# A change to a kernel

A Trainium2 kernel in raw Bass. Each change is traced through the code before it is run; then its result is given, and at the end why.

## The inputs

From the reference program:

~~~python
D_MODEL = 1024
BATCH = 1
SEQ = 512
DEPTH = 2
SSM_WIDTH = D_MODEL // 2
SSM_GROUP = 16
SSM_GROUPS = SSM_WIDTH // SSM_GROUP
SSM_STATE = 64
POOL_WIDTH = D_MODEL // 2
POOL_WINDOWS = (2, 4, 8, 16)
POOL_GROUP = POOL_WIDTH // len(POOL_WINDOWS)
HEAD_DIM = 64
N_HEADS = (D_MODEL // 2) // HEAD_DIM
N_KV_HEADS = 2
GQA_GROUP = N_HEADS // N_KV_HEADS
ATTN_WIDTH = N_HEADS * HEAD_DIM
KV_WIDTH = N_KV_HEADS * HEAD_DIM
BRANCH_WIDTH = D_MODEL // 2
N_BRANCH = 3
CMP_BLOCK = 32
CMP_STRIDE = 16
CMP_HIDDEN = 256
SEL_BLOCK = 64
SEL_TOP = 16
WINDOW = 512
Q_BLOCK = 64
ROPE_THETA = 10000.0
FF_HIDDEN = -(-8 * D_MODEL // (3 * 256)) * 256
DEEPNORM_ALPHA = (2 * DEPTH) ** 0.25
DEEPNORM_BETA = (8 * DEPTH) ** -0.25
LN_EPS = 1e-5
NEG = -1e30
IN_SIZES = (SSM_WIDTH, POOL_WIDTH, ATTN_WIDTH) + (KV_WIDTH,) * 6 + (3 * N_HEADS, N_BRANCH * D_MODEL)
IN_WIDTH = sum(IN_SIZES)
IN_OFFSETS = tuple(sum(IN_SIZES[:i + 1]) for i in range(len(IN_SIZES) - 1))
~~~

The reference program's inputs, by name, type and shape:

~~~text
x: float32 [1, 512, 1024]
positions: int32 [1, 512]
w_in: float32 [2, 1024, 5400]
ssm_a_re: float32 [2, 32, 64]
ssm_a_im: float32 [2, 32, 64]
ssm_log_dt: float32 [2, 32]
ssm_b_re: float32 [2, 32, 64, 16]
ssm_b_im: float32 [2, 32, 64, 16]
ssm_c_re: float32 [2, 32, 16, 64]
ssm_c_im: float32 [2, 32, 16, 64]
ssm_d: float32 [2, 512]
ssm_w_glu: float32 [2, 512, 1024]
pool_w: float32 [2, 4, 128, 128]
pool_scale: float32 [2, 512]
cmp_pos: float32 [2, 2, 32, 64]
cmp_w1: float32 [2, 2, 2048, 256]
cmp_b1: float32 [2, 2, 256]
cmp_w2: float32 [2, 2, 256, 64]
w_branch: float32 [2, 3, 512, 1024]
w_out: float32 [2, 1024, 1024]
ln_g: float32 [2, 2, 1024]
ln_b: float32 [2, 2, 1024]
ffn_w_in: float32 [2, 1024, 5632]
ffn_w_out: float32 [2, 2816, 1024]
~~~

## The kernel

This version passes the check below. Parts that the changes do not touch are left out, as marked.

~~~python
import math
from contextlib import ExitStack
import numpy as np
import concourse.bass as bass
from concourse import mybir
D, S, L, P = 1024, 512, 2, 128
KD = D // P
FF = 2816
KF = FF // P
HD, CH, NCMP, CSTR = 64, 256, 31, 16
NP = 32
SG, SC, SN = 32, 16, 64
# ... lines 13 to 30 left out
OQ0 = OB1 + 6
# ... lines 32 to 35 left out
OG = OF + NF
NSLAB = OG + NG
ACT_OUTS = OGL
# ... lines 39 to 55 left out
def build_program(nc, wstream, w1s, smalls, norms, consts, xin, pos, out):
# ... lines 57 to 61 left out
    ADD, SUB, MUL, MAX, MIN = ALU.add, ALU.subtract, ALU.mult, ALU.max, ALU.min
# ... lines 63 to 67 left out
    def place(name, at, shape, dt=f32):
# ... lines 69 to 86 left out
    raw = own("raw", [P, 2, 1024])
# ... lines 88 to 109 left out
    sin_t = own("sin_t", [P, S])
    kv_at = top[0]
    kro = own("kro", [P, 2, S])
    vtok = own("vtok", [P, 2, 4, P])
# ... lines 114 to 118 left out
    vct = own("vct", [2 * NP, P])
# ... lines 120 to 125 left out
    at = big_at + 8192 + 10 * S
# ... lines 127 to 146 left out
    at = big_at + 4096
# ... lines 148 to 152 left out
    at = xf_at
# ... lines 154 to 158 left out
    at = big_at + 8192
# ... lines 160 to 171 left out
    at = ys_at
# ... lines 173 to 181 left out
    at = big_at + 12288
    prob = more("prob", [P, 3, 2, S])
    probt = more("probt", [P, 2, 2, S])
    pct = more("pct", [2 * NP, S])
# ... lines 186 to 188 left out
    qraw_a = place("qraw_a", big_at + 11776, [P, S])
# ... lines 190 to 210 left out
    with ctx:
        ps = ctx.enter_context(nc.psum_tensor("ps", [P, 8, S], f32))
        def sem(name):
            return ctx.enter_context(nc.semaphore(name))
        raw_loaded = [sem("raw_loaded_even"), sem("raw_loaded_odd")]
        hi_ready, lo_ready, slab_done = sem("hi_ready"), sem("lo_ready"), sem("slab_done")
        act_out_freed, dve_out_freed = sem("act_out_freed"), sem("dve_out_freed")
        x_in = [sem("x_in_%d" % g) for g in range(4)]
        x_hi, x_ready = sem("x_hi"), sem("x_ready")
        consts_in, small_in = sem("consts_in"), sem("small_in")
        w1_in = [sem("w1_keys_in"), sem("w1_values_in")]
        rope_arg, rope_done = sem("rope_arg"), sem("rope_done")
        toep_zero = sem("toep_zero")
        qgate_psum, qgate_copied, qgate_tok, qgate_tanh = (sem(n) for n in ("qgate_psum", "qgate_copied", "qgate_tok", "qgate_tanh"))
        krot_psum, krot_done = sem("krot_psum"), sem("krot_done")
        vtok_psum, vtok_ready = sem("vtok_psum"), sem("vtok_ready")
        z_perm, z_ready = sem("z_perm"), sem("z_ready")
        z2_in = [sem("z2_keys_in"), sem("z2_values_in")]
        hid_tok, hid_copied, hid_psum, hid_biased, hid_ready = (
            sem(n) for n in ("hid_tok", "hid_copied", "hid_psum", "hid_biased", "hid_ready"))
        kc_psum, kc_ready = sem("kc_psum"), sem("kc_ready")
        masks_ready = sem("masks_ready")
        gelu_arg, gelu_tanh = sem("gelu_arg"), sem("gelu_tanh")
        dt_ready, angle_ready, sincos_ready = (sem(n) for n in ("dt_ready", "angle_ready", "sincos_ready"))
        lam_ready, eph_ready = (sem(n) for n in ("lam_ready", "eph_ready"))
        u_stored, u8_in = sem("u_stored"), [sem("u8_in_%d" % j) for j in range(4)]
        mats_even_ready, vt_psum, vt_ready, ka_psum, ka_copied, ka_ready, k_stored, k_zeroed = (
            sem(n) for n in ("mats_even_ready", "vt_psum", "vt_ready", "ka_psum", "ka_copied", "ka_ready", "k_stored", "k_zeroed"))
        mats_ready = [mats_even_ready, sem("mats_odd_ready")]
# ... lines 240 to 246 stand in the diff
            sem(n) for n in ("s_psum", "s_max", "s_exp", "s_ratio", "p_first", "p_second", "s_tpsum", "pt_first", "pt_second", "o_psum", "o_hi", "o_ready"))
        pool_ready, mix_psum, mix_hi, mix_ready = sem("pool_ready"), sem("mix_psum"), sem("mix_hi"), sem("mix_ready")
        glu_tanh, glu_raw, glu_hi, glu_ready = sem("glu_tanh"), sem("glu_raw"), sem("glu_hi"), sem("glu_ready")
        mg_tanh, mg_raw, mg_hi, mg_ready = sem("mg_tanh"), sem("mg_raw"), sem("mg_hi"), sem("mg_ready")
        r_ready, rt_psum, stats_done, var_ready, sd_ready, ln_bc, ln_psum, ln_norm, ln_x = (
            sem(n) for n in ("r_ready", "rt_psum", "stats_done", "var_ready", "sd_ready", "ln_bc", "ln_psum", "ln_norm", "ln_x"))
        ff_tanh, ff_raw, ff_hi, ff_ready = sem("ff_tanh"), sem("ff_raw"), sem("ff_hi"), sem("ff_ready")
        r_kept, out_done = sem("r_kept"), sem("out_done")
# ... lines 255 to 260 stand in the diff
            return qraws[j % 2], qsh_b if j else qsh_a, pc_b if j else pc_a
        def smv(name, *shape):
# ... lines 263 to 267 left out
        def cnv(name):
            a, b = CN[name]
            return cn[:, a:b]
# ... lines 271 to 283 left out
        def _(sp):
            with sp.Fori(0, L * NSLAB // 2) as h:
                for s in range(2):
                    sp.wait_ge(lo_ready, h * 2 + (s + 1))
                    sp.dma_start(raw[:, s, :], wstream[ds(h * 2 + s, 1), :, :].rearrange("a p n -> p (a n)"))\
                        .then_inc(raw_loaded[s], 16)
            sp.wait_ge(lo_ready, L * NSLAB + 1)
            sp.dma_start(raw[:, 0, :], wstream[L * NSLAB - 1, :, :]).then_inc(raw_loaded[0], 16)
            for g in range(4):
                sp.wait_ge(ln_x, (2 * L - 1) * 4 + (g + 1))
                sp.dma_start(out[:, 2 * g:2 * g + 2, :], xf[:, 2 * g:2 * g + 2, :]).then_inc(out_done, 16)
            sp.wait_ge(out_done, 64)
        @block.gpsimd
        def _(pool):
# ... lines 298 to 309 left out
            def tt(o, a, b, op):
                return pool.tensor_tensor(o, a, b, op)
            def cmul(orr, oi, ar, ai, br, bi, t1, t2):
                tt(t1, ar, br, MUL)
                tt(t2, ai, bi, MUL)
# ... lines 315 to 321 left out
            with pool.Fori(0, L) as l:
# ... lines 323 to 353 left out
                def load_y(j):
                    wait(y_stored, l * 64 + (16 * j + 16))
                    if j:
# ... lines 357 to 373 stand in the diff
                src = upool
                for k in range(4):
# ... lines 376 to 381 left out
                for g in range(4):
                    w = 2 << g
                    v = (pla, plb)[g % 2][:, g, :]
                    ic = cnv("icnt")[:, 16 * g:16 * g + w]
# ... lines 386 to 391 left out
                shift_q(3)
        @block.tensor
        def _(pe):
            def products(bank, slot, blocks, hi, lo, first=True, last=True):
                for i, (blk, k) in enumerate(blocks):
                    wh = whi[:, slot, blk * P:blk * P + P]
                    wl = wlo[:, slot, blk * P:blk * P + P]
                    pe.matmul(ps[:, bank, :], wh, hi[:, k, :], start=first and i == 0, stop=False)
                    pe.matmul(ps[:, bank, :], wh, lo[:, k, :], start=False, stop=False)
                    m = pe.matmul(ps[:, bank, :], wl, hi[:, k, :], start=False, stop=last and i == len(blocks) - 1)
                return m
            def x_slab(h, c, bank, freed, o, x_before=None):
                pe.wait_ge(lo_ready, h * 2 + (c + 3))
                pe.wait_ge(freed, o)
                for k in range(KD):
                    if x_before is not None and k % 2 == 0:
                        pe.wait_ge(x_ready, x_before + (k // 2 + 1))
# ... lines 409 to 415 stand in the diff
                do = l * DVE_OUTS
                with pe.Fori(0, NA1 // 2) as i:
                    for c in range(2):
                        pe.wait_ge(dve_out_freed, do + 4)
                        x_slab(hl_ + i, c, c, act_out_freed, ao + i * 2 + (c + 1), l * 8 if c == 0 else None)
# ... lines 421 to 426 left out
                for i in (2, 0, 1):
                    pe.wait_ge(act_out_freed, ao + 2 + 3)
                    pe.matmul(ps[:, 4 + i, :], cnv("rot"), pa[:, i, :], start=True, stop=True).then_inc(krot_psum, 1)
                pe.wait_ge(act_out_freed, ao + 2 + 6)
                for v in range(2):
                    for t in range(4):
                        m = pe.transpose(ps[:, 2 + v, P * t:P * t + P], pa[:, 4 + v, P * t:P * t + P], ident)
                    m.then_inc(vtok_psum, 1)
                def a2_slab(i):
                    x_slab(hl_ + (OA2 + i - i % 2) // 2, i % 2, i % 2, act_out_freed, ao + OA2 + (i + 1))
# ... lines 437 to 452 left out
                def s5_mats(b, j):
                    if j:
                        pe.wait_ge(ka_copied, b)
# ... lines 456 to 516 left out
                for h in range(2):
                    for m2 in range(2):
                        m = pe.matmul(ps[NP * h:NP * h + NCMP, 7, 0:HD], hgt[:, 2 + m2, NCMP * h:NCMP * h + NCMP], w2[:, 2 + m2, :],
# ... lines 520 to 524 left out
                for j in range(3):
                    s5_outputs(l * 4 + j, j)
                    s5_states(l * 4 + j + 1, j + 1)
                    b1_slab(2 * j + 2)
                    if j < 2:
# ... lines 530 to 536 stand in the diff
                    m.then_inc(cs_psum, 1)
# ... lines 538 to 544 stand in the diff
                    q = att_bufs(j)[0]
                    n = P * (t + 1)
                    for kv in range(2):
                        rows = slice(64 * kv, 64 * kv + 64)
                        pe.matmul(ps[:, sbank(i) + kv, 0:n], q[rows, P * t:P * t + P], kro[rows, br, 0:n], start=True, stop=False)
                    for kv in range(2):
                        m = pe.matmul(ps[:, sbank(i) + kv, P * t:n], identb[:, :], dmaskb[:, :], start=False, stop=True)
                    m.then_inc(s_psum, 1)
                def turned(i):
                    t = i % 8 // 2
                    pe.wait_ge(p_first, l * 32 + (i + 1))
# ... lines 556 to 576 stand in the diff
                    if part == 0:
                        pe.wait_ge(lo_ready, l * NSLAB + (n + 3))
                        pe.wait_ge(act_out_freed, ao + (n + 2))
                    m = products(6, n % 2, [(k, k) for k in range(4 * part, 4 * part + 4)], xh, xl, part == 0, part == 1)
                    if part == 1:
                        m.then_inc(slab_done, 1)
# ... lines 583 to 590 stand in the diff
                pe.wait_ge(y8_ready, l * 4 + 5)
                half_slab(OQ0 + 2, 0)
                half_slab(OQ0 + 2, 1)
# ... lines 594 to 616 stand in the diff
                for g in range(4):
                    if g == 3:
                        pe.wait_ge(o_ready, l * 4 + 5)
                    if g == 2:
                        pe.wait_ge(act_out_freed, ao + ACT_OUTS + 2)
# ... lines 622 to 625 left out
                with pe.Fori(0, NGL // 2) as i:
                    h = hl_ + OGL // 2 + i
                    pe.wait_ge(ys_ready, l * 4 + 4)
                    pe.wait_ge(act_out_freed, ao + ACT_OUTS + 2)
                    for c in range(2):
                        pe.wait_ge(lo_ready, h * 2 + (c + 3))
# ... lines 632 to 634 left out
                with pe.Fori(0, 2) as i:
                    pe.wait_ge(glu_ready, l * 4 + 4)
                    pe.wait_ge(mix_ready, l * 4 + 5)
                    for c in range(10):
# ... lines 639 to 641 left out
                        bank = (0, 2, 0, 1, 2)[q]
# ... lines 643 to 645 left out
                        pe.wait_ge(lo_ready, h * 2 + (c + 3))
# ... lines 647 to 652 left out
                        products(bank + 1, c % 2, four_up, hi, lo).then_inc(slab_done, 1)
# ... lines 654 to 665 left out
                for c in range(NO):
                    pe.wait_ge(lo_ready, (hl_ + OO // 2) * 2 + (c + 3))
# ... lines 668 to 681 left out
                def two_outputs(i, first=False):
                    for o in range(2):
                        for q in range(3):
                            c = 3 * o + q
                            pe.wait_ge(lo_ready, (hl_ + OG // 2 + i * 3) * 2 + (c + 3))
# ... lines 687 to 701 left out
        def _(act):
            def split_hi(h, c):
                act.wait_ge(raw_loaded[c % 2], (h + (c // 2 + 1)) * 16)
                act.wait_ge(slab_done, h * 2 + (c + 1))
                act.activation(whi[:, c % 2, :], raw[:, c % 2, :], ACT.Copy).then_inc(hi_ready, 1)
# ... lines 707 to 721 left out
            for g in range(4):
                act.wait_ge(x_in[g], 16)
                act.activation(xh[:, 2 * g:2 * g + 2, :], xf[:, 2 * g:2 * g + 2, :], ACT.Copy).then_inc(x_hi, 1)
                if g == 0:
                    split_hi(0, 0)
            act.wait_ge(rope_arg, 1)
            act.activation(sin_t[:, :], sin_t[:, :], ACT.Sin)
            act.activation(cos_t[:, :], cos_t[:, :], ACT.Sin).then_inc(rope_done, 1)
            with act.Fori(0, L) as l:
                hl_ = l * (NSLAB // 2)
                ao = l * ACT_OUTS
                def a1_split(i):
                    split_hi(hl_ + i // 2, i % 2 + 1)
                def a1_out(i):
                    slab_out(hl_ + i // 2, i % 2)
                    act.activation(pa[:, i, :], ps[:, i % 2, :], ACT.Copy).then_inc(act_out_freed, 1)
                a1_split(0)
                act.wait_ge(small_in, l * 16 + 16)
                act.activation(st[:, 0, :], smv("ldt"), ACT.Exp).then_inc(dt_ready, 1)
                a1_out(0)
                a1_split(1)
                a1_out(1)
                a1_split(2)
# ... lines 745 to 749 left out
                for i in range(2, NA1):
                    a1_out(i)
                    if i < NA1 - 1:
                        a1_split(i + 1)
# ... lines 754 to 759 left out
                act.activation(gqt[:, :], ps[:, 7, :], ACT.Copy).then_inc(qgate_copied, 1)
# ... lines 761 to 766 left out
                def a2_out(i):
# ... lines 768 to 771 left out
                    x.then_inc(act_out_freed, 1)
                def store_u(i):
                    act.wait_ge(act_out_freed, ao + 2 + (OA2 + i + 1))
# ... lines 775 to 778 left out
                def s5_mats(b):
# ... lines 780 to 786 left out
                    x.then_inc(ka_copied, 1)
# ... lines 788 to 829 left out
                def u_out(i, n, bank):
                    slab_out(hl_, n)
                    act.activation(upool[:, i, :], ps[:, bank, :], ACT.Copy).then_inc(act_out_freed, 1)
                def gate_out(g, n, bank):
                    slab_out(hl_, n)
                    act.activation(gates[:, g, :], ps[:, bank, :], ACT.Tanh, scale=0.5).then_inc(act_out_freed, 1)
                def query_out(j, n, bank):
                    slab_out(hl_, n)
                    act.activation(att_bufs(j)[0][:, :], ps[:, bank, :], ACT.Copy, scale=SCALE).then_inc(act_out_freed, 1)
# ... lines 839 to 882 left out
                def compressed_exp(j):
                    act.wait_ge(cs_shift, l * 4 + (j + 1))
                    pc = att_bufs(j)[2]
                    act.activation(pc[:, :, :, :], pc[:, :, :, :], ACT.Exp).then_inc(cs_exp, 1)
                def exps(i):
                    n = P * (i % 8 // 2 + 1)
                    act.wait_ge(s_max, l * 32 + (i + 1))
                    for kv in range(2):
                        x = act.activation(prob[:, i % 3, kv, 0:n], ps[:, sbank(i) + kv, 0:n], ACT.Exp,
                                           bias=tiny[:, 28 + 8 * (i % 3) + kv:29 + 8 * (i % 3) + kv],
                                           accum_out=tiny[:, 30 + 8 * (i % 3) + kv:31 + 8 * (i % 3) + kv])
                    x.then_inc(s_exp, 1)
                def scale(i):
                    n = P * (i % 8 // 2 + 1)
                    act.wait_ge(s_ratio, l * 32 + (i + 1))
                    act.activation(prob[:, i % 3, 0, 0:n], prob[:, i % 3, 0, 0:n], ACT.Copy, scale=tiny[:, 52 + 2 * (i % 3):53 + 2 * (i % 3)])\
                       .then_inc(p_first, 1)
                def heads_out(j):
                    act.wait_ge(o_psum, l * 4 + (j + 1))
                    act.activation(nsh[:, j, :], ps[:, 7, :], ACT.Copy).then_inc(o_hi, 1)
                compressed_exp(0)
# ... lines 904 to 906 left out
                gate_out(3, OQ0 + 2, 6)
                act.wait_ge(y_stored, l * 64 + 64)
                for i in range(32):
                    j, u = i // 8, i % 8
# ... lines 911 to 922 stand in the diff
                        split_hi(hl_, n + 1 + (1 if j == 3 and u == 0 else 0))
                    if i < 30:
                        exps(i + 2)
                    if u == 1:
                        if j < 3:
# ... lines 928 to 941 stand in the diff
                    act.activation(plh[:, g, :], ps[:, 4 + g, :], ACT.Copy, scale=smv("psc")[:, g:g + 1]).then_inc(mix_hi, 1)
                with act.Fori(0, NGL // 2) as i:
                    h = hl_ + OGL // 2 + i
                    for c in range(2):
                        split_hi(h, c + 1)
# ... lines 947 to 949 left out
                        act.activation(glh[:, ds(i * 2 + c, 1), :].rearrange("p a n -> p (a n)"), gv[:, :], ACT.Copy, scale=0.5).then_inc(glu_hi, 1)
                with act.Fori(0, 2) as i:
                    for c in range(10):
                        h = hl_ + OC // 2 + i * 5
                        split_hi(h, c + 1)
# ... lines 955 to 958 left out
                        if c in (5, 9):
                            pr = 0 if c == 5 else 1
                            act.wait_ge(mg_raw, l * 4 + i * 2 + (pr + 1))
                            act.activation(mgh[:, ds(i * 4 + 2 * pr, 2), :], acc[:, :, :], ACT.Copy, scale=0.5).then_inc(mg_hi, 1)
                for c in range(NO):
                    split_hi(hl_ + OO // 2, c + 1)
                ln_part(r1, l, 0, l * 2)
                with act.Fori(0, NF // 4) as i:
                    h = hl_ + OF // 2 + i * 2
                    for c in range(4):
                        split_hi(h, c + 1)
# ... lines 970 to 972 left out
                        else:
                            act.wait_ge(ff_raw, l * KF + i * 2 + (c // 2 + 1))
                            act.activation(hh[:, ds(i * 2 + c // 2, 1), :].rearrange("p a n -> p (a n)"), fb[:, c // 2, :], ACT.Copy, scale=0.5)\
                               .then_inc(ff_hi, 1)
                with act.Fori(0, 4) as i:
                    h = hl_ + OG // 2 + i * 3
                    for o in range(2):
                        for q in range(3):
                            split_hi(h, 3 * o + q + 1)
                        act.wait_ge(r_ready, l * 16 + 8 + i * 2 + (o + 1))
                        act.activation(xf[:, ds(i * 2 + o, 1), :].rearrange("p a n -> p (a n)"), rst[:, o, :], ACT.Copy).then_inc(r_kept, 1)
                ln_part(xf, l, 1, l * 2 + 1)
        @block.vector
        def _(dve):
            def split_lo(h, c):
                dve.wait_ge(hi_ready, h * 2 + (c + 1))
                dve.tensor_tensor(wlo[:, c % 2, :], raw[:, c % 2, :], whi[:, c % 2, :].bitcast(f32), SUB).then_inc(lo_ready, 1)
            def slab_out(h, c):
                dve.wait_ge(slab_done, h * 2 + (c + 3))
            def tt(o, a, b, op):
                return dve.tensor_tensor(o, a, b, op)
            def cmul(orr, oi, ar, ai, br, bi, t1, t2, conj=False, neg_i=False):
                tt(t1, ar, br, MUL)
                tt(t2, ai, bi, MUL)
                dve.drain()
                tt(orr, t1, t2, ADD if conj else SUB)
                dve.drain()
                tt(t1, ar, bi, MUL)
                tt(t2, ai, br, MUL)
                dve.drain()
                if neg_i:
                    return dve.scalar_tensor_tensor(oi, t1, -1.0, t2, MUL, SUB)
                return tt(oi, t1, t2, SUB if conj else ADD)
            def cmul4(orr, oi, ar, ai, br, bi, t, conj=False, taken=None):
                tt(t[0], ar, br, MUL)
# ... lines 1008 to 1036 left out
            def residual(dst, m, bank, x_m):
                dve.scalar_tensor_tensor(dst, xh[:, x_m, :].bitcast(f32), ALPHA, ps[:, bank, :], MUL, ADD).then_inc(dve_out_freed, 1)
# ... lines 1039 to 1066 left out
            dve.memset(tiny[:, 0:1], 0.0).then_inc(lo_ready, 2)
            dve.memset(tiny[:, 1:2], 0.0).then_inc(slab_done, 2)
            dve.memset(tiny[:, 2:3], 0.0).then_inc(act_out_freed, 2)
            dve.memset(tiny[:, 3:4], 0.0).then_inc(dve_out_freed, 4)
            dve.memset(tiny[:, 4:5], 0.0).then_inc(stats_done, 2)
            dve.memset(tiny[:, 5:6], 0.0).then_inc(o_ready, 1)
            dve.memset(tiny[:, 6:7], 0.0).then_inc(mix_ready, 1)
            dve.memset(tiny[:, 7:8], 0.0).then_inc(y8_ready, 1)
            dve.memset(tiny[:, 8:9], 0.0).then_inc(q_ready, 1)
            dve.memset(tiny[:, 9:10], 0.0).then_inc(mg_tanh, 1)
            def rotations():
                dve.wait_ge(consts_in, 48)
                dve.tensor_copy(kro[:, 1, :], kro[:, 0, :].bitcast(i32))
                dve.drain()
                dve.tensor_scalar(sin_t[:, :], kro[:, 1, :], cnv("inv"), None, MUL)
                dve.drain()
                to_phase(sin_t[:, :], cos_t[:, :], kro[:, 1, :])
                dve.tensor_scalar(sin_t[:, :], sin_t[:, :], cnv("sgn"), None, MUL).then_inc(rope_arg, 1)
                dve.tensor_copy(identb[:, :], cnv("ident")).then_inc(masks_ready, 1)
                dve.tensor_copy(dmaskb[:, :], cnv("dmask")).then_inc(masks_ready, 1)
                dve.memset(kct[:, :], 0.0)
                dve.memset(vct[:, :], 0.0)
            for g in range(4):
                dve.wait_ge(x_hi, g + 1)
                v = slice(2 * g, 2 * g + 2)
# ... lines 1092 to 1099 stand in the diff
                def a1_lo(i):
                    split_lo(hl_ + i // 2, i % 2 + 1)
                a1_lo(0)
                dve.wait_ge(dt_ready, l + 1)
                are, aim = smv("are"), smv("aim")
                tt(st[:, 1, :], are, st[:, 0, :], MUL)
                tt(st[:, 2, :], aim, st[:, 0, :], MUL)
                dve.drain()
                to_phase(st[:, 2, :], st[:, 3, :], st[:, 4, :]).then_inc(angle_ready, 1)
                a1_lo(1)
                a1_lo(2)
                dve.memset(hst[:, :, :, 0:1], 0.0)
                a1_lo(3)
                a1_lo(4)
# ... lines 1114 to 1125 left out
                dve.wait_ge(act_out_freed, ao + 2 + 4)
# ... lines 1127 to 1145 left out
                def input_mats(b, j):
                    dve.drain()
                    if j > 1:
                        dve.wait_ge(ka_psum, b - 1)
                    if j == 1:
                        dve.wait_ge(hid_tok, l + 1)
                    vmat, bch = vmats[j % 2], bchs[j % 2]
                    t1, t2 = ta[:, 0:64].rearrange("p (g c) -> p g c", g=4), tb[:, 0:64].rearrange("p (g c) -> p g c", g=4)
                    cmul(bch[:, 0, :, :], bch[:, 1, :, :], bc(coef[:, 0, 4 * j:4 * j + 4], 2, SC), bc(coef[:, 1, 4 * j:4 * j + 4], 2, SC),
                         par_c("bre", j), par_c("bim", j), t1, t2)
                    dve.drain()
                    t1, t2 = ta[:, 0:512].rearrange(v4, g=4, c=SC), tb[:, 0:512].rearrange(v4, g=4, c=SC)
                    cmul(vmat[:, 0, :, :].rearrange("p g (t c) -> p g t c", c=SC), vmat[:, 1, :, :].rearrange("p g (t c) -> p g t c", c=SC),
                         over(lam, 0, 8, j), over(lam, 1, 8, j), taps(bch[:, 0, :, :], 8), taps(bch[:, 1, :, :], 8), t1, t2)
                def output_mats(b, j):
                    dve.drain()
                    if j > 1:
                        dve.wait_ge(y_psum, b - 1)
                    wmat = wmats[j % 2]
                    t1, t2 = ta[:, :].rearrange(v4, g=4, c=SC), tb[:, :].rearrange(v4, g=4, c=SC)
                    cmul(wmat[:, 0, :, :].rearrange("p g (t c) -> p g t c", c=SC), wmat[:, 1, :, :].rearrange("p g (t c) -> p g t c", c=SC),
                         over(lam, 0, 9, j), over(lam, 1, 9, j), taps(par_c("cre", j), 9), taps(par_c("cim", j), 9), t1, t2, neg_i=True)\
                        .then_inc(mats_ready[j % 2], 1)
                def skips(j):
                    tt(skip[:, :, :], bc(cnv("ident")[0:SC, 0:SC], 1, 8), bc(smv("dsk")[0:SC, 8 * j:8 * j + 8], 2, SC), MUL)
                    dve.drain()
                def add_skip(b):
                    dve.wait_ge(ka_copied, b + 1)
                    tt(kam[:, :, 0:SC], kam[:, :, 0:SC], skip[:, :, :], ADD).then_inc(ka_ready, 1)
                a2_lo(0)
                input_mats(l * 4, 0)
# ... lines 1177 to 1185 left out
                a2_lo(2)
                output_mats(l * 4, 0)
# ... lines 1188 to 1193 stand in the diff
                    g4 = slice(4 * j, 4 * j + 4)
                    dve.drain()
# ... lines 1196 to 1211 left out
                    cmul4(hst[:, 0, :, 1:NCH + 1], hst[:, 1, :, 1:NCH + 1], eph[:, 0, g4, :], eph[:, 1, g4, :], gsc[:, 0, :, :], gsc[:, 1, :, :],
                          [x.rearrange(v3, g=4) for x in temps]).then_inc(h_ready, 1)
# ... lines 1214 to 1220 stand in the diff
                    dve.tensor_scalar(kct[rows, NP * h:NP * h + NCMP], ps[rows, 6, 0:NCMP], 0.5, None, MUL)
                for h in range(2):
                    rows = slice(NP * h, NP * h + NCMP)
# ... lines 1224 to 1230 stand in the diff
                skips(1)
                add_skip(l * 4 + 1)
                output_mats(l * 4 + 2, 2)
                for j in range(3):
                    scan(l * 4 + j + 1, j + 1)
                    b1_lo(2 * j + 4)
                    if j == 0:
                        input_mats(l * 4 + 3, 3)
                    if j == 1:
                        output_mats(l * 4 + 3, 3)
                    if j < 2:
                        b1_lo(2 * j + 5)
                        skips(j + 2)
# ... lines 1244 to 1252 stand in the diff
                def per_column(x):
                    return x.rearrange("p (t v) -> p t v", v=2).unsqueeze(3).to_broadcast([P, 4, 2, NP])
                def over_heads(name):
                    return cnv(name).rearrange("p (t n) -> p t n", n=NP).unsqueeze(2).to_broadcast([P, 4, 2, NP])
                def compressed_in(j, bank):
                    dve.wait_ge(cs_psum, l * 4 + (j + 1))
                    pc = att_bufs(j)[2]
                    tt(pc[:, :, :, :], ps[:, bank, 0:8 * NP].rearrange("p (t v n) -> p t v n", v=2, n=NP), over_heads("cadd"), ADD).then_inc(cs_taken, 1)
                def compressed_shift(j):
                    pc = att_bufs(j)[2]
                    dve.drain()
                    dve.tensor_reduce(mc, pc[:, :, :, :].rearrange("p t v n -> p (t v) n"), AX.X, MAX)
                    dve.drain()
                    tt(pc[:, :, :, :], pc[:, :, :, :], per_column(mc), SUB).then_inc(cs_shift, 1)
                def compressed_scale(j):
                    pc = att_bufs(j)[2]
                    dve.wait_ge(cs_exp, l * 4 + (j + 1))
                    dve.tensor_reduce(sc, pc[:, :, :, :].rearrange("p t v n -> p (t v) n"), AX.X, ADD)
                    dve.drain()
                    dve.reciprocal(sc, sc)
                    dve.drain()
                    tt(al.rearrange("p (t v) -> p t v", v=2), sc.rearrange("p (t v) -> p t v", v=2), gq[:, :, 6 * j:6 * j + 4:3], MUL)
                    dve.drain()
                    tt(pc[:, :, :, :], pc[:, :, :, :], per_column(al), MUL)
                    dve.drain()
                    tt(pc[:, :, :, :], pc[:, :, :, :], over_heads("c01"), MUL).then_inc(cs_ready, 1)
# ... lines 1279 to 1283 left out
                def scale(i):
                    j, t, br = i // 8, i % 8 // 2, i % 2
# ... lines 1286 to 1290 left out
                    tt(rat, rat, gq[:, t, 6 * j + 1 + br:6 * j + 5 + br:3], MUL).then_inc(s_ratio, 1)
                    dve.drain()
                    dve.tensor_scalar(prob[:, i % 3, 1, 0:n], prob[:, i % 3, 1, 0:n], rat[:, 1:2], None, MUL).then_inc(p_second, 1)
                def heads_low(j):
                    dve.wait_ge(o_hi, l * 4 + (j + 1))
                    tt(nsl[:, j, :], ps[:, 7, :], nsh[:, j, :].bitcast(f32), SUB).then_inc(o_ready, 1)
# ... lines 1297 to 1307 left out
                def gelu_low(j):
                    dve.wait_ge(ys_hi, l * 4 + (j + 1))
# ... lines 1310 to 1316 stand in the diff
                max_part(1)
                scale(0)
                compressed_scale(0)
# ... lines 1320 to 1338 stand in the diff
                    if u == 3:
# ... lines 1340 to 1349 stand in the diff
                    dve.scalar_tensor_tensor(pll[:, g, :], ps[:, 4 + g, :], smv("psc")[:, g:g + 1], plh[:, g, :].bitcast(f32), MUL, SUB)\
                       .then_inc(mix_ready, 1)
                with dve.Fori(0, NGL // 2) as i:
                    h = hl_ + OGL // 2 + i
                    for c in range(2):
                        split_lo(h, c + 1)
# ... lines 1356 to 1363 left out
                with dve.Fori(0, 2) as i:
                    h = hl_ + OC // 2 + i * 5
# ... lines 1366 to 1424 left out
                def two_outputs(i, first=False):
                    h = hl_ + OG // 2 + i * 3
                    for o in range(2):
                        split_lo(h, 3 * o + 1)
# ... lines 1429 to 1432 left out
                        split_lo(h, 3 * o + 2)
                        split_lo(h, 3 * o + 3)
# ... lines 1435 to 1443 left out
                with dve.Fori(0, 3) as i:
                    two_outputs(i + 1)
                dve.wait_ge(r_kept, l * 8 + 8)
                stats_of(l * 16 + 15, 7, 1)
                ln_part(xf, l * 2 + 1)
def packed(v):
    f = np.float32
    w_in, w_br = v["w_in"], v["w_branch"]
    heads = np.concatenate([np.r_[h * HD:(h + 1) * HD] for j in range(4) for h in (j, j + 4)])
    stream = np.zeros((L, NSLAB, P, 8, P), f)
    def chunks(w, cols):
        return w[:, cols].reshape(-1, P, len(cols)).transpose(1, 0, 2)
    for l in range(L):
        n = 0
        def put(*parts):
            nonlocal n
            at = 0
            for part in parts:
                stream[l, n, :, at:at + part.shape[1], :] = part
                at += part.shape[1]
# ... lines 1464 to 1485 left out
        br = [w_br[l, 0], w_br[l, 1], w_br[l, 2][heads]]
# ... lines 1487 to 1538 left out
    rot = np.zeros((P, P), f)
# ... lines 1540 to 1572 left out
~~~

## The check

Each version is built for the chip and then run in the instruction-level simulator with its race detector on. The run must end, and the outputs must be finite and agree with the reference within bounds. A version can fail by a data race, a semaphore race, a deadlock, NaN or inf, wrong values, a read of memory that it has not written, or a refusal by the build. The simulator fills memory that was never written with NaN and refuses most reads of bytes that still belong to an earlier tile.

## Change 1, to the kernel above

~~~diff
--- before.py
+++ after.py
@@ -240,7 +240,7 @@
         toep_in = [sem("toep_in_even"), sem("toep_in_odd")]
         x_state_psum, x_state_taken, h_ready, y_psum, y8_ready, y_stored, yfm_in = (sem(n) for n in ("x_state_psum", "x_state_taken", "h_ready", "y_psum", "y8_ready", "y_stored", "yfm_in"))
         ygelu_ready, ys_hi, ys_ready = sem("ygelu_ready"), sem("ys_hi"), sem("ys_ready")
-        q_shifted, q_ready = sem("q_shifted"), sem("q_ready")
+        qrot_psum, q_shifted, q_ready = sem("qrot_psum"), sem("q_shifted"), sem("q_ready")
         cs_psum, cs_taken, cs_shift, cs_exp, cs_ready, cs_tpsum, cs_tready = (
             sem(n) for n in ("cs_psum", "cs_taken", "cs_shift", "cs_exp", "cs_ready", "cs_tpsum", "cs_tready"))
         s_psum, s_max, s_exp, s_ratio, p_first, p_second, s_tpsum, pt_first, pt_second, o_psum, o_hi, o_ready = (
@@ -255,6 +255,9 @@
         block = ctx.enter_context(nc.Block())
         def sbank(i):
             return 4 if i % 2 == 0 else 0
+        def turned_at(i, kv):
+            n = P * (i % 8 // 2 + 1)
+            return (2, n * kv) if n <= S // 2 else (2 + kv, 0)
         def first_slab(j):
             return OAT + 4 * j
         def att_bufs(j):
@@ -357,17 +360,15 @@
                         wait(yfm_in, l * 64 + 16 * j)
                     pool.dma_start(yfm[:, j:j + 1, :].rearrange("p a (t n) -> p (a t) n", n=NCH), scr_y[j].rearrange("c t g n -> g (c t) n")).then_inc(yfm_in, 16)
                 def shift_q(j):
-                    slab = OQ0 if j == 0 else first_slab(j - 1)
+                    slab = first_slab(j - 1)
                     wait(act_out_freed, l * ACT_OUTS + 2 + (slab + 1))
                     q, q_shift, _ = att_bufs(j)
                     for a in range(0, P, HD):
                         h = HD // 2
                         pool.dma_start(q_shift[a:a + h, :], q[a + h:a + HD, :]).then_inc(q_shifted, 16)
                         pool.dma_start(q_shift[a + h:a + HD, :], q[a:a + h, :]).then_inc(q_shifted, 16)
-                for j in range(3):
+                for j in range(4):
                     load_y(j)
-                shift_q(0)
-                load_y(3)
                 shift_q(1)
                 shift_q(2)
                 wait(o_ready, l * 4 + 2)
@@ -409,7 +410,6 @@
                     m = products(bank, c % 2, [(k, k)], xh, xl, k == 0, k == KD - 1)
                 m.then_inc(slab_done, 1)
             ident = cnv("ident")
-            pe.wait_ge(masks_ready, 2)
             with pe.Fori(0, L) as l:
                 hl_ = l * (NSLAB // 2)
                 ao = l * ACT_OUTS
@@ -530,7 +530,6 @@
                         b1_slab(2 * j + 3)
                         s5_mats(l * 4 + j + 2, j + 2)
                 def compressed_scores(j, bank):
-                    pe.wait_ge(q_ready, l * 4 + (j + 2))
                     q = att_bufs(j)[0]
                     for t in range(4):
                         m = pe.matmul(ps[:, bank, 2 * NP * t:2 * NP * t + 2 * NP], q[:, P * t:P * t + P], kct[:, :], start=True, stop=True)
@@ -538,7 +537,7 @@
                 def compressed_turned(j):
                     pc = att_bufs(j)[2]
                     for t in range(4):
-                        m = pe.transpose(ps[0:2 * NP, 6, P * t:P * t + P], pc[:, t, :, :].rearrange("p v n -> p (v n)"), ident)
+                        m = pe.transpose(ps[0:2 * NP, 3, P * t:P * t + P], pc[:, t, :, :].rearrange("p v n -> p (v n)"), ident)
                     m.then_inc(cs_tpsum, 1)
                 def scores(i):
                     j, t, br = i // 8, i % 8 // 2, i % 2
@@ -556,21 +555,25 @@
                     pe.wait_ge(p_second, l * 32 + (i + 1))
                     for k in range(t + 1):
                         for kv in range(2):
-                            m = pe.transpose(ps[:, 2 + kv, P * k:P * k + P], prob[:, i % 3, kv, P * k:P * k + P], ident)
+                            bank, at = turned_at(i, kv)
+                            m = pe.transpose(ps[:, bank, at + P * k:at + P * k + P], prob[:, i % 3, kv, P * k:P * k + P], ident)
                     m.then_inc(s_tpsum, 1)
                 def weighted(i):
                     j, t, br = i // 8, i % 8 // 2, i % 2
-                    if br == 0:
-                        if t == 0:
-                            pe.wait_ge(o_ready, l * 4 + (j + 1))
-                            pe.wait_ge(cs_tready, l * 4 + (j + 1))
-                        pe.matmul(ps[:, 7, P * t:P * t + P], vct[:, :], pct[:, P * t:P * t + P], start=True, stop=False)
+                    if i % 8 == 0:
+                        pe.wait_ge(o_ready, l * 4 + (j + 1))
                     pe.wait_ge(pt_first, l * 32 + (i + 1))
                     pe.wait_ge(pt_second, l * 32 + (i + 1))
                     for k in range(t + 1):
                         for kv in range(2):
-                            m = pe.matmul(ps[64 * kv:64 * kv + 64, 7, P * t:P * t + P], vtok[:, br, k, 64 * kv:64 * kv + 64],
-                                          probt[:, i % 2, kv, P * k:P * k + P], start=False, stop=br == 1 and k == t)
+                            pe.matmul(ps[64 * kv:64 * kv + 64, 7, P * t:P * t + P], vtok[:, br, k, 64 * kv:64 * kv + 64],
+                                      probt[:, i % 2, kv, P * k:P * k + P], start=i % 8 == 0 and k == 0, stop=False)
+                    if i % 8 == 3:
+                        pe.wait_ge(cs_tready, l * 4 + (j + 1))
+                    if br and t:
+                        for t2 in range(t) if t == 1 else ():
+                            pe.matmul(ps[:, 7, P * t2:P * t2 + P], vct[:, :], pct[:, P * t2:P * t2 + P], start=False, stop=True)
+                        m = pe.matmul(ps[:, 7, P * t:P * t + P], vct[:, :], pct[:, P * t:P * t + P], start=False, stop=True)
                     if i % 8 == 7:
                         m.then_inc(o_psum, 1)
                 def half_slab(n, part):
@@ -583,8 +586,13 @@
                 pe.wait_ge(lo_ready, l * NSLAB + (OQ0 + 4))
                 pe.wait_ge(vt_ready, l * 4 + 4)
                 products(4, (OQ0 + 1) % 2, [(k, k) for k in range(KD)], xh, xl).then_inc(slab_done, 1)
+                pe.wait_ge(ka_copied, l * 4 + 4)
+                pe.wait_ge(act_out_freed, ao + 2 + (OQ0 + 1))
+                pe.matmul(ps[:, 2, :], cnv("rot"), qraw_a[:, :], start=True, stop=True).then_inc(qrot_psum, 1)
                 s5_outputs(l * 4 + 3, 3)
-                compressed_scores(0, 2)
+                pe.wait_ge(masks_ready, 2)
+                pe.wait_ge(q_ready, l * 4 + 2)
+                compressed_scores(0, 3)
                 pe.wait_ge(act_out_freed, ao + (OQ0 + 4))
                 scores(0)
                 scores(1)
@@ -594,23 +602,19 @@
                 for i in range(32):
                     j, u = i // 8, i % 8
                     n = first_slab(j) + u // 2 - (1 if j == 3 else 0)
-                    if u == 0:
-                        pe.wait_ge(act_out_freed, ao + 2 + first_slab(j))
-                        pe.wait_ge(cs_ready, l * 4 + (j + 1))
                     if u == 6 and j < 3:
-                        pe.wait_ge(act_out_freed, ao + 2 + n)
-                        compressed_scores(j + 1, 6)
+                        pe.wait_ge(q_ready, l * 4 + (j + 3))
                     turned(i)
-                    if u == 0:
-                        compressed_turned(j)
+                    if u == 0 and j:
+                        compressed_scores(j, 3)
                     if i < 30:
                         scores(i + 2)
-                    if u == 0:
-                        pe.wait_ge(cs_tready, l * 4 + (j + 1))
-                    if u == 6 and j < 3:
-                        pe.wait_ge(cs_taken, l * 4 + (j + 2))
+                    if u == 2:
+                        pe.wait_ge(cs_ready, l * 4 + (j + 1))
                     if j < 3 or u > 1:
                         half_slab(n, u % 2)
+                    if u == 2:
+                        compressed_turned(j)
                     weighted(i)
                 wp = smv("wpool", 4, P)
                 pe.wait_ge(pool_ready, l + 1)
@@ -911,12 +915,10 @@
                     b = l * 4 + j
                     n = first_slab(j) + u // 2 - (1 if j == 3 else 0)
                     act.wait_ge(s_tpsum, l * 32 + (i + 1))
-                    act.activation(probt[:, i % 2, 0, 0:P * (u // 2 + 1)], ps[:, 2, 0:P * (u // 2 + 1)], ACT.Copy).then_inc(pt_first, 1)
-                    if u == 0:
-                        act.wait_ge(cs_tpsum, b + 1)
-                        act.activation(pct[:, :], ps[0:2 * NP, 6, :], ACT.Copy).then_inc(cs_tready, 1)
-                        if j:
-                            heads_out(j - 1)
+                    bank, at = turned_at(i, 0)
+                    act.activation(probt[:, i % 2, 0, 0:P * (u // 2 + 1)], ps[:, bank, at:at + P * (u // 2 + 1)], ACT.Copy).then_inc(pt_first, 1)
+                    if u == 0 and j:
+                        heads_out(j - 1)
                     if i < 31:
                         scale(i + 1)
                     if u % 2 == 0 and not (j == 3 and u == 2):
@@ -928,14 +930,16 @@
                             query_out(j + 1, n, 6)
                         act.wait_ge(gelu_arg, l * 5 + j + 2)
                         act.activation(ygt[:, :], ygt[:, :], ACT.Tanh, scale=GELU_B).then_inc(gelu_tanh, 1)
+                    if u == 0 and j:
+                        compressed_exp(j)
                     if u == 2:
+                        act.wait_ge(cs_tpsum, b + 1)
+                        act.activation(pct[:, :], ps[0:2 * NP, 3, :], ACT.Copy).then_inc(cs_tready, 1)
                         act.wait_ge(ygelu_ready, b + 1)
                         act.activation(ysh[:, j, :].rearrange("p (n t) -> p n t", t=TAP), ygt[:, :].rearrange("p (t n) -> p n t", n=NCH), ACT.Copy, scale=0.5)\
                            .then_inc(ys_hi, 1)
                     if u in (3, 5, 7):
                         gate_out(3 * j + 4 + u // 2 - 1, n, 6)
-                    if u == 7 and j < 3:
-                        compressed_exp(j + 1)
                 heads_out(3)
                 for g in range(4):
                     act.wait_ge(mix_psum, l * 4 + (g + 1))
@@ -1092,8 +1096,7 @@
                 tt(xl[:, v, :], xf[:, v, :], xh[:, v, :].bitcast(f32), SUB).then_inc(x_ready, 1)
                 if g == 0:
                     split_lo(0, 0)
-                if g == 1:
-                    rotations()
+            rotations()
             with dve.Fori(0, L) as l:
                 hl_ = l * (NSLAB // 2)
                 ao = l * ACT_OUTS
@@ -1188,6 +1191,7 @@
                 a2_lo(3)
                 skips(0)
                 add_skip(l * 4)
+                input_mats(l * 4 + 1, 1)
                 def b1_lo(i):
                     split_lo(hl_ + OB1 // 2, i)
                 def scan(b, j):
@@ -1214,7 +1218,7 @@
                 b1_lo(1)
                 dve.wait_ge(hid_biased, l + 1)
                 gelu(hid[:, :, :], hgt[:, :, :], l * 5).then_inc(hid_ready, 1)
-                input_mats(l * 4 + 1, 1)
+                output_mats(l * 4 + 1, 1)
                 dve.wait_ge(kc_psum, l + 1)
                 for h in range(2):
                     rows = slice(HD * h, HD * h + HD)
@@ -1224,7 +1228,6 @@
                     x = dve.tensor_scalar(vct[rows, HD * h:HD * h + HD], ps[rows, 7, 0:HD], 0.5, None, MUL)
                 x.then_inc(kc_ready, 1)
                 b1_lo(2)
-                output_mats(l * 4 + 1, 1)
                 scan(l * 4, 0)
                 b1_lo(3)
                 input_mats(l * 4 + 2, 2)
@@ -1244,9 +1247,12 @@
                         add_skip(l * 4 + j + 2)
                 def rope(j):
                     q, q_shift, _ = att_bufs(j)
-                    dve.wait_ge(q_shifted, l * 256 + (64 * j + 64))
+                    if j == 0:
+                        dve.wait_ge(qrot_psum, l + 1)
+                    else:
+                        dve.wait_ge(q_shifted, l * 192 + 64 * j)
                     tt(qt1[:, :], q[:, :], cos_t[:, :], MUL)
-                    tt(q_shift[:, :], q_shift[:, :], sin_t[:, :], MUL)
+                    tt(q_shift[:, :], q_shift[:, :] if j else ps[:, 2, :], sin_t[:, :], MUL)
                     dve.drain()
                     tt(q[:, :], qt1[:, :], q_shift[:, :], ADD).then_inc(q_ready, 1)
                 mc, sc, al = tiny[:, 0:8], tiny[:, 8:16], tiny[:, 16:24]
@@ -1310,7 +1316,7 @@
                     dve.scalar_tensor_tensor(ysl[:, j, :].rearrange("p (n t) -> p n t", t=TAP), ygt[:, :].rearrange("p (t n) -> p n t", n=NCH), 0.5,
                                              ysh[:, j, :].rearrange("p (n t) -> p n t", t=TAP).bitcast(f32), MUL, SUB).then_inc(ys_ready, 1)
                 rope(0)
-                compressed_in(0, 2)
+                compressed_in(0, 3)
                 compressed_shift(0)
                 max_part(0)
                 split_lo(hl_, OQ0 + 3)
@@ -1320,19 +1326,22 @@
                 for i in range(32):
                     j, u = i // 8, i % 8
                     n = first_slab(j) + u // 2 - (1 if j == 3 else 0)
-                    if u == 6 and j < 3:
-                        compressed_in(j + 1, 6)
+                    bank, at = turned_at(i, 1)
                     dve.wait_ge(s_tpsum, l * 32 + (i + 1))
-                    dve.tensor_copy(probt[:, i % 2, 1, 0:P * (u // 2 + 1)], ps[:, 3, 0:P * (u // 2 + 1)]).then_inc(pt_second, 1)
+                    dve.tensor_copy(probt[:, i % 2, 1, 0:P * (u // 2 + 1)], ps[:, bank, at:at + P * (u // 2 + 1)]).then_inc(pt_second, 1)
                     if i < 31:
                         scale(i + 1)
                     if i < 30:
                         max_part(i + 2)
                     if u == 0 and j:
                         heads_low(j - 1)
+                        compressed_in(j, 3)
+                        compressed_shift(j)
                     if u % 2 == 0 and not (j == 3 and u == 2):
                         split_lo(hl_, n + 1 + (1 if j == 3 and u == 0 else 0))
                     if u == 1:
+                        if j:
+                            compressed_scale(j)
                         gelu_in(j)
                     if u == 2:
                         gelu_out(j)
@@ -1340,10 +1349,6 @@
                         gelu_low(j)
                     if u == 4 and j < 3:
                         rope(j + 1)
-                    if u == 6 and j < 3:
-                        compressed_shift(j + 1)
-                    if u == 7 and j < 3:
-                        compressed_scale(j + 1)
                 heads_low(3)
                 for g in range(4):
                     dve.wait_ge(mix_hi, l * 4 + (g + 1))
~~~

### Trace

1. Hunks in order.
- Semaphore `qrot_psum` is added.
- `turned_at` maps a turned block to a PSUM bank and column.
- Pool drops `shift_q(0)`.
- PE's early `masks_ready` wait moves down to just before `compressed_scores(0, 3)`.
- `compressed_scores` loses its own `q_ready` wait, and `compressed_turned` goes from bank 6 to bank 3.
- `turned` uses `turned_at`. `weighted` starts bank 7 with the probability products and adds the compressed product at odd `i`, `t>=1`.
- The prelude adds a rotation matmul into bank 2. The PE loop moves the compressed scores to `u==0` and their transpose to `u==2`.
- ACT and DVE follow those moves: `pct` copy at `u==2`, `compressed_exp` at `u==0`, `compressed_in`/`shift` at `u==0`, `compressed_scale` at `u==1`.
- `rotations()` runs after the x loop.
- `input_mats(...,1)` and `output_mats(...,1)` move earlier.
- `rope(0)` reads bank 2, and the `q_shifted` counts change.

2. `q_shifted`: three calls of `shift_q` per layer, four DMAs of 16 each, give 192. The wait is `l * 192 + 64 * j`: 64, 128, 192, then 256 for l=1, j=1. Could shift 2 start before rope(1) has waited? It waits for the output of `first_slab(1)`, made at j=1, u=1. PE at i=6 has already waited `q_ready` for `l*4+3`, which is rope(1). The counts match and are ordered.

3. rope(0): PE waits `act_out_freed, ao + 2 + (OQ0 + 1)`, so `qraw_a` is written, then multiplies by `rot` into bank 2. DVE waits `qrot_psum, l + 1`. The `tensor_tensor` has one PSUM input, which is legal. Is the sign right? `sin_t` already carries `sgn`. The contents of `rot` and the K rope are left out. K's `krot_psum` path uses the same matrix, which suggests a plain swap, but the printed lines do not show it. `turned(0)` overwrites bank 2 only after PE waited `q_ready, l * 4 + 2`, so rope's read is finished.

4. `masks_ready`: does an earlier PE use of `rot` or `ident` now lack an order with the constants DMA? The rot matmuls wait on ACT outputs. ACT waited `rope_arg` before its loop, and DVE set that after `consts_in, 48`. `identb` and `dmaskb` are read in `scores`, after the moved wait. Closed for the printed uses. ACT reaches `rope_arg` after the x loop and DVE needs only `x_hi`, so the move of `rotations()` makes no cycle.

5. Accumulation in bank 7. i%8=0: t=0, k=0, both kv have start=True. kv 0 writes partitions 0-63 and clears quadrants 0 and 1; kv 1 clears quadrants 2 and 3. The Trainium skill's page on PSUM gives the zero region as the bank by the quadrants written, so neither clears the other. i%8=1 adds on columns 0-127. i%8=2 finds columns 128-255 clear and overwrites, k=1 adds. At i%8=3 the compressed product goes to t2=0 and t=1; at 5 to t=2; at 7 to t=3. Each column block gets it once, with bits set. `m` at i%8=7 is the last matmul, so `o_psum` is sound.

6. Bank 3. For j=1, u=0, the previous reader is DVE's copy for i=7 in bank 3. PE waited `pt_second` for it in `weighted(7)`, then `compressed_scores(1, 3)` writes. DVE reads in `compressed_in(j, 3)`. `compressed_turned(1)` writes at u=2 after `cs_ready, l * 4 + 2`, which follows that read. ACT copies `pct`. `turned(12)` writes bank 3 again; PE waited `cs_tready` at i%8=3 in `weighted(11)`. For j=0 the same order holds, with `compressed_scale(0)` before the loop. `pct` for j=2 is written after `cs_tpsum`, behind `weighted(15)` in PE order. Ordered.

7. Does the new sequence lock? j=1, u=0: PE issues turned, compressed scores, scores(10), half slab, then needs `o_ready`. DVE runs copy, scale(9), max_part(10), `heads_low(0)`, then `compressed_in`. `heads_low` needs ACT's `heads_out(0)`, which needs `o_psum` from `weighted(7)`. ACT's exps(10) needs max_part(10), issued earlier on DVE. `compressed_exp(1)` needs `cs_shift`, which follows. At u=1 DVE scales; at u=2 PE waits `cs_ready` only after `turned` and `scores`. ACT waits `cs_tpsum` after its exps. At u=3 `weighted` waits `cs_tready`. No cycle in the loop.

8. Removed waits around bank 6: compressed scores and turns no longer touch it, and `half_slab` keeps `act_out_freed, ao + (n + 2)`. `cs_taken` now has no PE waiter, but bank 3 reuse is closed by `cs_ready`.

9. Moved DVE matrices. `input_mats(l*4+1, 1)` waits `hid_tok, l + 1` before the next B1 `split_lo` calls. Whether PE reaches `hid_tok` without those slabs lies in lines 437 to 452, left out. `output_mats(...,1)` now precedes `kc_psum`; whether `wmats[1]` overlays `hgt` or `w2` is left out too. `pc_b` now lives through u=2, while `qsh_b` is filled from u=1; their placements are left out. No verdict rests on these.

10. Packed turned blocks. `turned_at`: for t=0, n=128, so kv 0 is (2, 0) and kv 1 is (2, 128). For t=1, n=256, giving (2, 0) and (2, 256). Both halves end at or before column 512 and so fit. For t=2 and t=3 the banks are 2 and 3. What are the readers at i=0?
- ACT: `act.wait_ge(s_tpsum, l * 32 + (i + 1))`, then it reads `ps[:, 2, 0:128]`.
- DVE: `dve.wait_ge(s_tpsum, l * 32 + (i + 1))`, then it reads `ps[:, 2, 128:256]`.

Both wait for the same value and neither waits for the other before its read: `pt_first` and `pt_second` are waited by PE only.

11. Is that harmful although both only read, at disjoint columns? The Trainium skill's PSUM page says any two different engines in one bank and quadrant at once raise `PSUM_COLLISION`, ScalarE read with VectorE read and disjoint columns included, and readers mostly get wrong data. Both reads cover all four quadrants. Before the change kv 0 was in bank 2 and kv 1 in bank 3, so the pair was apart. i=1 (t=0), i=2 and i=3 (t=1), and each later j with u below 4 repeat it; the last trips of each j (u=4 to 7) are apart. Could earlier work on one engine force an order at i=0? ACT arrives after scale(0) and exps(1), and DVE after its compressed scale and its own scale work; both can be ready when `s_tpsum` rises. No semaphore separates them.

12. Weighing. The byte ranges of the two reads are disjoint, so a detector that looks only at overlapping writes would not see them; one that keeps the bank rule meets the fault at i=0 of layer 0. Counts and loop waits otherwise hold on the printed lines. The left-out overlays and the `hid_tok` placement carry smaller risk. The forecast is a PSUM bank conflict between ACT and DVE on bank 2 at the first turned block, with a pass as the main alternative.

Verdict before the run: it fails with a data race (chance of passing: 42 in 100).

### Result

The version failed with a data race.

~~~text
PsumBankConflict: PSUM bank conflict (core 0): Activation READ(ps) and the earlier DVE READ(ps) both use PSUM bank 2, partitions 0-31, and nothing orders them: the earlier instruction is DVE instruction #250 and engine Activation is only synchronized with DVE instructions through #244.
Prior Instruction I-5938 : DVE TensorCopy wait:S[s_tpsum]>=R[DVE_tmp_5909] out=[dt.float32@probt_126_set+512:[[2048, 128], [1, 128]]] in=[dt.float32@ps_set+1152:[[4096, 128], [1, 128]]]  update:S[pt_second]++1
Current Instruction I-4340 : ACT Activation wait:S[s_tpsum]>=R[Activation_tmp_4322] out=[dt.float32@probt_126_set:[[2048, 128], [1, 128]]] in=[dt.float32@ps_set+1024:[[4096, 128], [1, 128]], 0, 1, 0] func=ActivationFunctionType.Copy  update:S[pt_first]++1
~~~

## Why change 1 failed

Another version passed the same check. Against the failing version (the hunks that bear on the fault; 8 others are left out):

~~~diff
--- before.py
+++ after.py
@@ -563,7 +565,8 @@
                     if i % 8 == 0:
                         pe.wait_ge(o_ready, l * 4 + (j + 1))
                     pe.wait_ge(pt_first, l * 32 + (i + 1))
-                    pe.wait_ge(pt_second, l * 32 + (i + 1))
+                    if t > 1:
+                        pe.wait_ge(pt_second, l * 16 + (4 * j + (i % 8 - 3)))
                     for k in range(t + 1):
                         for kv in range(2):
                             pe.matmul(ps[64 * kv:64 * kv + 64, 7, P * t:P * t + P], vtok[:, br, k, 64 * kv:64 * kv + 64],
@@ -915,8 +918,11 @@
                     b = l * 4 + j
                     n = first_slab(j) + u // 2 - (1 if j == 3 else 0)
                     act.wait_ge(s_tpsum, l * 32 + (i + 1))
-                    bank, at = turned_at(i, 0)
-                    act.activation(probt[:, i % 2, 0, 0:P * (u // 2 + 1)], ps[:, bank, at:at + P * (u // 2 + 1)], ACT.Copy).then_inc(pt_first, 1)
+                    w = P * (u // 2 + 1)
+                    if u < 4:
+                        act.activation(probt[:, i % 2, :, 0:w], ps[:, 2, 0:2 * w].rearrange("p (v n) -> p v n", v=2), ACT.Copy).then_inc(pt_first, 1)
+                    else:
+                        act.activation(probt[:, i % 2, 0, 0:w], ps[:, 2, 0:w], ACT.Copy).then_inc(pt_first, 1)
                     if u == 0 and j:
                         heads_out(j - 1)
                     if i < 31:
@@ -1326,9 +1336,9 @@
                 for i in range(32):
                     j, u = i // 8, i % 8
                     n = first_slab(j) + u // 2 - (1 if j == 3 else 0)
-                    bank, at = turned_at(i, 1)
-                    dve.wait_ge(s_tpsum, l * 32 + (i + 1))
-                    dve.tensor_copy(probt[:, i % 2, 1, 0:P * (u // 2 + 1)], ps[:, bank, at:at + P * (u // 2 + 1)]).then_inc(pt_second, 1)
+                    if u > 3:
+                        dve.wait_ge(s_tpsum, l * 32 + (i + 1))
+                        dve.tensor_copy(probt[:, i % 2, 1, 0:P * (u // 2 + 1)], ps[:, 3, 0:P * (u // 2 + 1)]).then_inc(pt_second, 1)
                     if i < 31:
                         scale(i + 1)
                     if i < 30:
~~~

`turned_at` returns `(2, n * kv)` whenever `n <= S // 2`. With t=0, n is 128, so kv 0 lies at bank 2 column 0 and kv 1 at bank 2 column 128. The message agrees: a bank is 512 fp32, so `ps_set+1024` is bank 2 column 0 and `ps_set+1152` is column 128. The output `probt_126_set+512` is slot 0, kv 1, so i%8 is 0, likely i=0.

ACT copies kv 0 and DVE copies kv 1. Both wait only for `s_tpsum` at the same value. `pt_first` and `pt_second` are waited on by PE alone, so ACT is synchronized with DVE only through #244 while the read is #250.

The deciding rule, in the message and the PSUM skill page, is that two engines must not use one bank and quadrant together, reads against reads and disjoint columns included. The passing kernel kept `ps[:, 2, ...]` for ACT and `ps[:, 3, ...]` for DVE.

The repair gives ACT both halves for `u < 4` in one `activation` and leaves DVE the bank 3 copy for `u > 3`. PE's `pt_second` wait is recounted to `l * 16 + (4 * j + (i % 8 - 3))`, which is 1 to 4 for i=4 to 7. This cures the conflict.

The skill page measures ScalarE-read with VectorE-read collisions on trn2 as an error plus mostly wrong read data. A chip would be harmed when the reads overlap (not run).

The trace in hindsight. Steps 10 and 11 decided it: one `s_tpsum` value released both readers into bank 2, and the read-read rule applied.

Step 4 is false in "DVE needs only `x_hi`": at g=0 `split_lo(0, 0)` also waits `hi_ready` at 1, and `rotations()` waits `consts_in` at 48. ACT issues `split_hi(0, 0)` before its `rope_arg` wait, so the absence of a cycle stands.

Step 3 on `rot` and step 9 on `hid_tok` and the overlays rested on left-out lines. Eight hunks of the passing version are left out, so the page does not show whether it keeps those moves, and its pass does not settle them here. The failure itself settles the bank conflict, and that the detector counts two reads.

To carry over. When a change packs two PSUM regions into one bank, list which engine evacuates each region and look for a semaphore between those engines, even if both only read disjoint columns.
